# A change to a kernel

A Trainium2 kernel in raw Bass. Each change is traced through the code before it is run; then its result is given, and at the end why.

## The inputs

From the reference program:

~~~python
D_MODEL = 1024
BATCH = 1
SEQ = 1024
DEPTH = 1
CTX_LEN = 256
GRID_W = 64
DN_HEADS = 4
DN_DK = 128
DN_DV = 128
SSM_HEADS = 8
SSM_P = 64
SSM_N = 128
SSM_G = 2
CHUNK = 64
CONV_K = 3
N_EXPERTS = 16
EC_CAPACITY_FACTOR = 2
D_EXPERT = 512
EPS = 1e-6
DN_QK = DN_HEADS * DN_DK
DN_VW = DN_HEADS * DN_DV
SSM_DI = SSM_HEADS * SSM_P
SSM_BC = SSM_G * SSM_N
D_MIX = DN_VW + SSM_DI
CONV_SPLITS = (DN_QK, DN_QK, DN_VW, SSM_DI, SSM_BC, SSM_BC)
CONV_CH = sum(CONV_SPLITS)
REST_SPLITS = (DN_VW, SSM_DI, 2 * DN_HEADS, 2 * DN_HEADS, 2 * SSM_HEADS)
D_IN_PROJ = CONV_CH + sum(REST_SPLITS)
kernel_name = "hybrid_dit_deltanet_ssd_ecmoe"
_drawn_inputs = setup_inputs
def setup_inputs(seed: int = 0) -> dict:
    key = jax.random.key(seed)
    ks = jax.random.split(key, 24)
    f32 = jnp.float32
    def nrm(k, shape, scale):
        return jax.random.normal(k, shape, f32) * scale
    def a_log(k, shape):
        return jnp.log(jax.random.uniform(k, shape, f32, 1.0, 16.0))
    def dt_bias(k, shape):
        dt = jnp.exp(jax.random.uniform(k, shape, f32, float(np.log(1e-3)), float(np.log(1e-1))))
        return dt + jnp.log(-jnp.expm1(-dt))
    return {
        "x": nrm(ks[0], (BATCH, SEQ, D_MODEL), 1.0),
        "c": nrm(ks[1], (BATCH, D_MODEL), 1.0),
        "ctx": nrm(ks[2], (BATCH, CTX_LEN, D_MODEL), 1.0),
        "c_ctx": nrm(ks[3], (D_MODEL,), 1.0),
        "ada_w": nrm(ks[4], (DEPTH, D_MODEL, 6 * D_MODEL), 0.3 * D_MODEL ** -0.5),
        "ada_b": nrm(ks[5], (DEPTH, 6 * D_MODEL), 0.02),
        "norm_g": 1.0 + nrm(ks[6], (DEPTH, 4, D_MODEL), 0.1),
        "w_in": nrm(ks[7], (DEPTH, D_MODEL, D_IN_PROJ), D_MODEL ** -0.5),
        "conv_w": nrm(ks[8], (DEPTH, CONV_CH, CONV_K, CONV_K), 1.0 / CONV_K),
        "conv_b": nrm(ks[9], (DEPTH, CONV_CH), 0.02),
        "dn_A_log": a_log(ks[10], (DEPTH, 2, DN_HEADS)),
        "dn_dt_bias": dt_bias(ks[11], (DEPTH, 2, DN_HEADS)),
        "dn_norm_g": 1.0 + nrm(ks[12], (DEPTH, DN_DV), 0.1),
        "ssm_A_log": a_log(ks[13], (DEPTH, 2, SSM_HEADS)),
        "ssm_dt_bias": dt_bias(ks[14], (DEPTH, 2, SSM_HEADS)),
        "ssm_D": 1.0 + nrm(ks[15], (DEPTH, SSM_HEADS), 0.1),
        "ssm_norm_g": 1.0 + nrm(ks[16], (DEPTH, SSM_DI), 0.1),
        "w_out": nrm(ks[17], (DEPTH, D_MIX, D_MODEL), D_MIX ** -0.5),
        "router_w": nrm(ks[18], (DEPTH, D_MODEL, N_EXPERTS), D_MODEL ** -0.5),
        "exp_w_gate": nrm(ks[19], (DEPTH, N_EXPERTS, D_MODEL, D_EXPERT), D_MODEL ** -0.5),
        "exp_w_up": nrm(ks[20], (DEPTH, N_EXPERTS, D_MODEL, D_EXPERT), D_MODEL ** -0.5),
        "exp_w_down": nrm(ks[21], (DEPTH, N_EXPERTS, D_EXPERT, D_MODEL), D_EXPERT ** -0.5),
    }
def setup_inputs(seed=0):
    import zlib
    import numpy as np
    out = dict(_drawn_inputs(seed))
    spreads = {}
    factors = {'ctx': 31.077,
     'c_ctx': 33.638,
     'conv_b': 3.783,
     'dn_A_log': 3.173,
     'dn_norm_g': 3.249,
     'ssm_D': 30.134,
     'ssm_A_log': 3.371,
     'ssm_dt_bias': 2.968,
     'ssm_norm_g': 3.802}
    for name, (base, spread) in spreads.items():
        noise = np.random.default_rng([zlib.crc32(name.encode()), seed]).standard_normal(out[name].shape)
        drawn = base * np.exp(spread * noise) if base else spread * noise
        out[name] = jnp.asarray(drawn.astype(out[name].dtype))
    for name, factor in factors.items():
        out[name] = (out[name] * factor).astype(out[name].dtype)
    return out
~~~

## The kernel

This version passes the check below. Parts that the changes do not touch are left out, as marked.

~~~python
from contextlib import ExitStack
import concourse.bass as bass
from concourse import mybir
P = 128
F32 = mybir.dt.float32
U32 = mybir.dt.uint32
ALU = mybir.AluOpType
ACT = mybir.ActivationFunctionType
AX = mybir.AxisListType
EPS = 1e-6
NEG = -1.0e30
def hybrid_block(nc, x, c, ctx, c_ctx, ada_w, ada_b, norm_g, w_in, conv_w, conv_b, dn_A_log, dn_dt_bias,
                 dn_norm_g, ssm_A_log, ssm_dt_bias, ssm_D, ssm_norm_g, w_out, router_w,
                 exp_w_gate, exp_w_up, exp_w_down, out):
    T, D = x.shape[1:]
    TC = ctx.shape[1]
    DN_H, DK, SSM_H, SSM_P, SSM_G, GW = 4, 128, 8, 64, 2, 64
    KD = D // P
# ... lines 19 to 21 left out
    E_N, F = exp_w_gate.shape[1], exp_w_gate.shape[3]
# ... lines 23 to 35 left out
    BL = 32
    NB = P // BL
# ... lines 38 to 54 left out
    with ExitStack() as es:
# ... lines 56 to 58 left out
        def sem(name):
            if name not in sems:
                sems[name] = es.enter_context(nc.semaphore(name))
            return sems[name]
        ident = sb("ident", [P, P])
# ... lines 64 to 96 left out
        def take(n):
            at[0] += n
            assert at[0] <= AREA, at[0]
            return arena[:, at[0] - n:at[0]]
        kT = take(DN_H * TA).rearrange("p (h t) -> p h t", h=DN_H)
        qT = take(DN_H * T).rearrange("p (h t) -> p h t", h=DN_H)
        BT = take(SSM_G * TA).rearrange("p (h t) -> p h t", h=SSM_G)
# ... lines 104 to 159 left out
        ps = [es.enter_context(nc.psum_tensor(f"ps{i}", [P, 512], F32)) for i in range(8)]
# ... lines 161 to 241 left out
        def heads(ap, h=DN_H):
            return ap.rearrange("p (h n) -> p h n", h=h)
# ... lines 244 to 253 left out
        E, AT, Xd, Yd, W, Y, Q, kgT, qgT, QE, ktail, R, U, S = ([] for _ in range(14))
        E8, xdt, xw, hs, ost, XY = ([] for _ in range(6))
        for d in range(2):
            for lst in (W, Y, Q, kgT, qgT):
                lst.append(take(L4).rearrange("p (h n) -> p h n", h=DN_H))
            if d == 1:
                at[0] = W0 + KD * TA + KD * P
                for lst in (E, AT):
                    for _ in range(2):
# ... lines 263 to 273 left out
        for _ in range(2):
# ... lines 275 to 321 left out
        def pe_scan(pe):
            mm = nc.tensor.matmul
            def per_head(out, lhsT, rhs):
                for h in range(DN_H):
                    last = mm(out[:, h * P:(h + 1) * P], lhsT[:, h, :], rhs[:, h, :], start=True, stop=True)
# ... lines 327 to 356 left out
            def solve(step):
# ... lines 358 to 362 left out
                else:
                    rhs = heads(vtok[:, tile_of(step), :])
                per_head(bB[d], Y[d], rhs).then_inc(sem("s_xr"), 1)
            def outputs(step):
# ... lines 367 to 372 left out
                for h in range(DN_H):
                    o = bC[d][:, h * P:(h + 1) * P]
                    mm(o, qgT[d][:, h, :], S[d][:, h, :], start=True, stop=False)
                    last = mm(o, QE[d][:, h, :], U[d][:, h, :], start=False, stop=True)
# ... lines 377 to 382 left out
            def from_state(step):
# ... lines 384 to 387 left out
                for g in range(SSM_G):
                    last = mm(D_[:, g * 256:(g + 1) * 256], CT[:, g, cols(t)],
                              flat(hs[d][:, g * HPG:(g + 1) * HPG, :]), start=True, stop=True)
                last.then_inc(sem("s_fs"), 1)
            def from_chunk(step):
# ... lines 393 to 396 left out
                for h in range(SSM_H):
                    for half in (slice(0, P // 2), slice(P // 2, P)):
                        last = mm(D_[half, h * SSM_P:(h + 1) * SSM_P], E8[d][:, h, half], xdt[d][:, h, :],
                                  start=True, stop=True)
                last.then_inc(sem("s_fc"), 1)
            def to_state(step):
# ... lines 403 to 406 left out
                for g in range(SSM_G):
                    last = mm(D_[:, g * 256:(g + 1) * 256], Btok[:, t, g * P:(g + 1) * P],
# ... lines 409 to 440 left out
        def act_scan(act):
# ... lines 442 to 449 left out
            def scaled_x(step):
# ... lines 451 to 454 left out
                for h in range(SSM_H):
                    last = a(xdt[d][:, h, :], xtok[:, t, h * SSM_P:(h + 1) * SSM_P], ACT.Copy,
                             scale=sp[:, t, d, DN_H + h:DN_H + h + 1])
                last.then_inc(sem("s_xd"), 1)
            def tail_k(step):
# ... lines 460 to 462 left out
                for h in range(DN_H):
                    last = a(ktail[d][:, h, :], ktail[d][:, h, :], ACT.Copy, scale=wtail[:, t, d, h:h + 1])
                last.then_inc(sem("s_kt"), 1)
            def evac(src, dst, step, after, name):
                d, n = step
                act.wait_ge(sem(after[0]), after[1])
                a(flat(dst), src[:], ACT.Copy).then_inc(sem(name), 1)
            for s in range(-2, 2 * NS):
# ... lines 471 to 488 left out
                if lat(own):
# ... lines 490 to 493 left out
                    a(ost[d][:, 0:QK], bC[d][:], ACT.Copy).then_inc(sem("s_o"), 1)
# ... lines 495 to 502 left out
        def dve_scan(dve, link):
# ... lines 504 to 513 left out
            def block_p(step):
                d, n = step
                dve.wait_ge(sem("s_blk"), part(4, step, 2))
                v.tensor_tensor(Y[d], Yd[d], heads(bA[d][:]), ALU.subtract).then_inc(sem("s_py"), 1)
            def block_y(step):
                d, n = step
                dve.wait_ge(sem("s_blk"), part(4, step, 4))
                v.tensor_tensor(Y[d], Y[d], heads(bA[d][:]), ALU.add).then_inc(sem("s_py"), 1)
# ... lines 522 to 546 left out
            def y_off(step):
# ... lines 548 to 551 left out
                v.tensor_tensor(heads(ost[d][:, QK:QK + DI], SSM_H), heads(d_bank("yoff", step)[:], SSM_H),
# ... lines 553 to 592 left out
        def pool_scan(pool):
# ... lines 594 to 616 left out
            def tail_x(step):
# ... lines 618 to 621 left out
                p.tensor_tensor(xw[d], heads(xtok[:, t, :], SSM_H), bc(wtail[:, t, d, SM], SSM_P), ALU.mult)\
# ... lines 623 to 651 left out
        def sp_scan(sp_, last_in):
# ... lines 653 to 663 left out
            def load_at(step):
# ... lines 665 to 669 left out
                for b in range(NB - 1):
                    rows = slice(BL * (b + d), BL * (b + d + 1))
                    cc = slice(BL * (b + 1), P) if d == 0 else slice(0, BL * (b + 1))
                    sp_.dma_start(AT[d][rows, :, cc], kk[rows, :, cc]).then_inc(sem(f"ld_at{d}"), 16)
            def load_xy(step):
# ... lines 675 to 678 left out
                for dst, x_ in ((Xd[d], 0), (Yd[d], 1)):
                    xy = xy_dram[d, x_, t].rearrange("h b (j i) -> b j h i", i=BL)
                    for b in range(NB):
                        rows = slice(BL * b, BL * (b + 1))
# ... lines 683 to 722 left out
            for s in range(-2, 2 * NS):
# ... lines 724 to 726 left out
                if s < 0:
# ... lines 728 to 730 left out
                    continue
# ... lines 732 to 751 left out
        fb = [take(D) for _ in range(2)]
        bb = [take(D) for _ in range(2)]
        zb_ = [take(DI) for _ in range(2)]
        zt_ = [take(QK).rearrange("p (h n) -> p h n", h=DN_H) for _ in range(2)]
        xr = [take(D) for _ in range(2)]
        mixT = [take(D).rearrange("p (k n) -> p k n", k=KD) for _ in range(2)]
        h2 = [take(D) for _ in range(2)]
        h2T = [take(D).rearrange("p (k n) -> p k n", k=KD) for _ in range(2)]
        rowv = take(3 * D).rearrange("p (r n) -> p r n", r=3)
        assert at[0] <= XT0
        at[0] = W0
        wo = take(KD * D).rearrange("p (k n) -> p k n", k=KD)
        x2 = take(NL * D).rearrange("p (t n) -> p t n", t=NL)
        E2, TH = 2 * E_N, T // 2
        affT = take(TH)[0:E2, :]
        row5 = take(D)
        aff = take(NL * E_N).rearrange("p (t n) -> p t n", t=NL)
        sqj = take(D)
# ... lines 770 to 772 left out
        two = take(4 * E2).rearrange("p (r n) -> p r n", r=4)
        pick = take(2 * E_N).rearrange("p (r n) -> p r n", r=2)
        same = take(P)
        idxT = take(E_N).bitcast(U32)
        gateT = take(E_N)
# ... lines 778 to 783 stand in the diff
            wg = take(KD * F).rearrange("p (k n) -> p k n", k=KD)
            wu = take(KD * F).rearrange("p (k n) -> p k n", k=KD)
            wd = take(KF * D).rearrange("p (k n) -> p k n", k=KF)
# ... lines 787 to 793 stand in the diff
        assert at[0] <= W0 + KD * D
        gu_bank = (2, 6)
        LE = 2
        EL = E_N - LE
        yt = x2
        x2r, yr = (xs[EL % NX - 2], xs[EL % NX - 1]), (xs[EL % NX], xs[EL % NX + 1])
# ... lines 800 to 807 stand in the diff
        out_t = out.rearrange("a (t p) d -> (a t) p d", p=P)
        out_rows = out.rearrange("a t d -> (a t) d")
        ORD = [NL // 2 - 1 - t // 2 if t % 2 == 0 else NL // 2 + t // 2 for t in range(NL)]
        def scan_over(eng):
            eng.wait_ge(sem("y_zero"), 32 * NL)
            for d in range(2):
                eng.wait_ge(sem(f"st_o{d}"), 16 * NL)
        def sp_tail(sp_):
# ... lines 816 to 818 left out
            def load(t):
# ... lines 820 to 824 left out
                for dst, src in ((fb[s], scan_dram[0, o]), (bb[s], scan_dram[1, o]), (zb_[s], z_dram[o]),
                                 (zt_[s], zt_dram[:, :, cols(o)].rearrange("h e t -> e h t"))):
                    sp_.dma_start(dst, src).then_inc(sem(f"m_in{s}"), 16)
# ... lines 828 to 841 left out
            sp_.wait_ge(sem("mps"), NL)
            for i in range(2):
                sp_.wait_ge(sem(f"h2_out{i}"), 16 * NL // 2)
            def load_in(e):
                s = e % 2
# ... lines 847 to 863 stand in the diff
            sp_.wait_ge(sem("x2_out"), 16 * NL)
            for t in range(NL):
                sp_.dma_start(yt[:, t, :], y_t[t]).then_inc(sem(f"tile_in{t // 2}"), 16)
            sp_.wait_ge(sem("out"), 16 * NL)
            sp_.wait_ge(sem("out_rows"), 16 * LE)
        def pe_tail(pe):
            mm, tr = nc.tensor.matmul, nc.tensor.transpose
            scan_over(pe)
            for r in range(4):
# ... lines 873 to 876 left out
                for k in range(KD):
                    last = tr(ps[2 * (r % 2) + k // 4][:, (k % 4) * P:(k % 4 + 1) * P], rcol[:, r, k:k + 1].to_broadcast([P, P]),
                              ident[:])
                last.then_inc(sem("rowps"), 1)
            pe.wait_ge(sem("rowv"), 4)
            def back(t):
# ... lines 883 to 886 left out
                for k in range(KD):
                    last = tr(ps[6 + k // 4][:, (k % 4) * P:(k % 4 + 1) * P], h2[s][:, k * P:(k + 1) * P], ident[:])
                last.then_inc(sem("h2ps"), 1)
            def router(t):
# ... lines 891 to 894 left out
                for k in range(KD):
                    last = mm(ps[1][:, 0:E_N], h2T[s][:, k, :], rw[:, k, :], start=(k == 0), stop=(k == KD - 1))
                last.then_inc(sem("logit"), 1)
            for t in range(NL):
# ... lines 899 to 902 left out
                for k in range(KD):
                    last = tr(ps[k // 4][:, (k % 4) * P:(k % 4 + 1) * P], fb[s][:, k * P:(k + 1) * P], ident[:])
# ... lines 905 to 911 left out
                for h in range(2):
                    if t == 0:
                        pe.wait_ge(sem(f"wo_in{h}"), 16)
                    for k in range(KD):
                        last = mm(ps[2 + 2 * s + h][:], mixT[s][:, k, :], wo[:, k, h * 512:(h + 1) * 512],
# ... lines 917 to 924 left out
            for q in range(NL // 2):
                last = tr(ps[2][0:E2, cols(q)], aff[:, 2 * q:2 * q + 2, :].rearrange("p s n -> p (s n)"), ident[:])
            last.then_inc(sem("affps"), 1)
            pe.wait_ge(sem("route"), 3)
            for r, src in enumerate((topv, topf, topvr, topfr)):
                last = tr(ps[0][:, r * E2:(r + 1) * E2], src, ident[0:E2, 0:E2])
# ... lines 931 to 953 stand in the diff
                if e >= 1:
                    pe.wait_ge(sem("hidT"), e)
                for k in range(KF):
                    last = tr(ps[1][:, k * P:(k + 1) * P], hid[e % 2][:, k * P:(k + 1) * P], ident[:])
                last.then_inc(sem("hidps"), 1)
            def down(e):
                s = e % 2
                pe.wait_ge(sem("hidT"), e + 1)
                pe.wait_ge(sem(f"d_in{s}"), 16 * (e // 2 + 1))
                if e >= 1:
                    pe.wait_ge(sem("ye"), e)
                for h in range(2):
                    for k in range(KF):
# ... lines 967 to 979 stand in the diff
                    pe.wait_ge(sem("ye"), EL + 1)
                    for h in range(2):
                        last = mm(ps[gu_bank[EL % 2] + h][:], same, ye[EL % 2][:, h * 512:(h + 1) * 512], start=True, stop=True)
# ... lines 983 to 990 stand in the diff
            a = nc.scalar.activation
            scan_over(act)
            def sqrt_of(src, dst, n, name, c):
                a(dst, src, ACT.Sqrt, scale=1.0 / n, bias=eps1[:]).then_inc(sem(name), c)
            def front(t):
# ... lines 996 to 1007 left out
            def mix_t(t):
# ... lines 1009 to 1012 left out
                for k in range(4):
                    last = a(mixT[s][:, 4 + k, :], ps[1][:, k * P:(k + 1) * P], ACT.Copy,
                             scale=vcols[:, V_SG + k:V_SG + k + 1])
                last.then_inc(sem("mixT"), 1)
            def back_sum(t):
# ... lines 1018 to 1025 left out
                a(sm[s][:, 2:3], sm[s][:, 2:3], ACT.Sqrt, scale=1.0 / D, bias=eps1[:]).then_inc(sem("bsq"), 1)
            def back_x2(t):
                s = t % 2
                act.wait_ge(sem("x2"), t + 1)
                a(sqj[:, 0:D], x2[:, ORD[t], :], ACT.Square, accum_out=sm[s][:, 3:4]).then_inc(sem("bsq"), 1)
                act.wait_ge(sem("bsq"), 5 * t + 4)
                a(sm[s][:, 3:4], sm[s][:, 3:4], ACT.Sqrt, scale=1.0 / D, bias=eps1[:]).then_inc(sem("bsq"), 1)
            def h2_t(t):
# ... lines 1034 to 1037 left out
                for h in range(2):
                    last = a(h2T[s][:, 4 * h:4 * h + 4, :], heads(ps[6 + h][:]), ACT.Copy)
# ... lines 1040 to 1046 left out
                if t + 1 < NL:
                    front(t + 1)
                if 1 <= t <= NL:
                    back_sum(t - 1)
                    back_x2(t - 1)
            act.wait_ge(sem("route"), 1)
# ... lines 1053 to 1063 stand in the diff
                a(rstd[:, i:i + 1], ssq[:, i:i + 1], ACT.Sqrt, scale=1.0 / D, bias=eps1[:]).then_inc(sem("ysq"), 1)
# ... lines 1065 to 1072 stand in the diff
                        tile_root(t)
# ... lines 1074 to 1086 stand in the diff
                act.wait_ge(sem("rows"), i + 1)
                root_of(NL + i, yr[i])
        def dve_tail(dve, link):
            v = nc.vector
            scan_over(dve)
            m = mods[:, :, 0]
# ... lines 1093 to 1098 left out
            def front(t):
# ... lines 1100 to 1102 left out
                link(v.tensor_tensor(heads(bb[s][:, QK:D], SSM_H),
                                     xtok[:, ORD[t], :].rearrange("p (h n) -> p h n", h=SSM_H),
                                     bc(sbc[:, 48:56], SSM_P), ALU.mult))
                link(v.tensor_tensor(fb[s][:, QK:D], fb[s][:, QK:D], bb[s][:, QK:D], ALU.add))
                v.tensor_tensor(fb[s][:, QK:D], fb[s][:, QK:D], zb_[s], ALU.mult).then_inc(sem("merged"), 1)
            def front_r(t):
# ... lines 1109 to 1111 left out
                v.tensor_tensor(heads(fb[s][:, 0:QK]), heads(fb[s][:, 0:QK]), bc(rs[s][:, 0:DN_H], P), ALU.mult)
                v.tensor_tensor(heads(fb[s][:, QK:D], SSM_G), heads(fb[s][:, QK:D], SSM_G),
# ... lines 1114 to 1146 left out
            for r in range(4):
# ... lines 1148 to 1150 left out
                v.tensor_copy(dst[:, 512:D], ps[2 * (r % 2) + 1][:]).then_inc(sem("rowv"), 1)
# ... lines 1152 to 1190 left out
            v.tensor_copy(idxT, pick[:, 1]).then_inc(sem("route"), 1)
            v.tensor_tensor(gateT, va, vb, ALU.max).then_inc(sem("route"), 1)
            dve.wait_ge(sem("route"), 5)
            def scaled(i, src):
                dve.wait_ge(sem("ysq"), 2 * i + 2)
                link(v.reciprocal(rstd[:, i:i + 1], rstd[:, i:i + 1]))
# ... lines 1197 to 1208 stand in the diff
                if 1 <= e < E_N:
                    s = (e - 1) % 2
                    dve.wait_ge(sem("down"), e)
                    if e >= 3:
                        dve.wait_ge(sem("y_sc"), 16 * (e - 2))
                    v.tensor_scalar(ye[s][:, 0:512], ps[4][:], gateT[:, e - 1:e], None, ALU.mult)
                    v.tensor_scalar(ye[s][:, 512:D], ps[5][:], gateT[:, e - 1:e], None, ALU.mult).then_inc(sem("ye"), 1)
            dve.wait_ge(sem("ye"), E_N - 1)
            dve.wait_ge(sem(f"xs_in{EL % NX}"), 16 * (E_N // NX + 1))
            v.tensor_tensor(yr[0], yr[0], ye[EL % 2], ALU.add).then_inc(sem("rows"), 1)
            dve.wait_ge(sem("affps"), 4)
            dve.wait_ge(sem(f"xs_in{EL % NX + 1}"), 16 * (E_N // NX + 1))
            for h in range(2):
                hs_ = slice(h * 512, (h + 1) * 512)
                ins = v.tensor_tensor(yr[1][:, hs_], yr[1][:, hs_], ps[gu_bank[EL % 2] + h][:], ALU.add)
# ... lines 1224 to 1231 left out
            for i in range(LE):
                link(scaled(NL + i, yr[i]))
                dve.wait_ge(sem(f"xs_in{EL % NX - 2 + i}"), 16 * (E_N // NX + 1))
                v.tensor_tensor(yr[i], yr[i], x2r[i], ALU.add).then_inc(sem("fin"), 1)
        def pool_tail(pool):
# ... lines 1237 to 1245 left out
            pool.wait_ge(sem("y_zero"), 32 * NL)
            def gather(e):
                p.indirect_dma_start(xs[e % NX], None, h2_dram,
                                     bass.IndirectOffsetOnAxis(ap=idxT[:, e:e + 1], axis=0))\
                    .then_inc(sem(f"xs_in{e % NX}"), 16)
# ... lines 1251 to 1257 stand in the diff
                pool.wait_ge(sem("fin"), t + 1)
# ... lines 1259 to 1265 stand in the diff
                    for i in range(LE):
                        rows_in(x2r[i], out_rows, EL + i, EL % NX - 2 + i)
                pool.wait_ge(sem("ye"), e + 1)
                if e >= 1:
                    pool.wait_ge(sem("y_sc"), 16 * e)
# ... lines 1271 to 1273 left out
            for i in range(LE):
                rows_in(yr[i], y_dram, EL + i, EL % NX + i)
            for i in range(LE):
                pool.wait_ge(sem(f"xs_in{i}"), 16 * (E_N // NX + 1))
# ... lines 1278 to 1287 left out
        GRP = P // BL
# ... lines 1289 to 1302 left out
        def staged(job):
            n = [0, 0]
            for k, j in enumerate([j for m in range(NM + 1) for j in jobs[m] if j[0] in ("kk", "qk")]):
                if j == job:
                    return k % 2, n[k % 2]
                n[k % 2] += 16 * (1 + NB) if j[0] == "kk" else 16
# ... lines 1309 to 1314 left out
        def _(sp_):
# ... lines 1316 to 1319 left out
            for dst, src in small[N_VROWS:]:
                sp_.dma_start(dst, src).then_inc(sem("small_in"), 16)
            for t in range(NT):
                src = x_t[t] if t < NL else ctx_t[t - NL]
                sp_.dma_start(xall[:, t, :], src).then_inc(sem(f"tile_in{t // 2}"), 16)
# ... lines 1325 to 1331 left out
            def batch_loads():
                for i in range(2):
                    sp_.wait_ge(sem(f"stg_out{i}"), 16 * (1 + NB) * NT // 2)
                sp_.wait_ge(sem("g_out"), 80)
                bd = bd_dram.rearrange("w (d r) (b i) -> w d (r b) i", d=2, i=BL)
                R0 = NL * DN_H * NB
# ... lines 1338 to 1351 left out
            def tokens_out(j):
                m = BY_DVE[j]
                sp_.wait_ge(sem("tok_turned"), j + 1)
                for q in range(NB):
                    rows = slice(BL * q, BL * (q + 1))
                    sp_.dma_start(tok_dram[j, :, rows].rearrange("(b t) f -> t b f", t=BL),
                                  cacc[n_conv(m) % 2][rows, 0:TA].rearrange("t (b f) -> t b f", f=BL))\
                        .then_inc(sem(f"turned_out{j % 2}"), 16)
            def tokens_in(j):
                kind, i = tiles[BY_DVE[j]][1:3]
                sp_.wait_ge(sem(f"turned_out{j % 2}"), 16 * (DN_H // 2 + NB * (j // 2 + 1)))
                sp_.wait_ge(sem("xy_out"), 128)
                src = tok_dram[j].rearrange("(n p) c -> p n c", p=P)
                if kind == "v":
                    if j > 0:
                        sp_.wait_ge(sem("v_in"), 16 * j)
                    sp_.dma_start(vtok[:, :, i * P:(i + 1) * P], src).then_inc(sem("v_in"), 16)
                else:
                    sp_.dma_start(xtok[:, :, i * P:(i + 1) * P], src).then_inc(sem("loaded"), 16)
            for m in range(NM):
# ... lines 1372 to 1381 left out
                for kind, i, part in (jobs[mj] if mj >= 0 else []):
# ... lines 1383 to 1396 left out
                    elif kind == "kk":
# ... lines 1398 to 1400 left out
                        for b in range(NB):
                            rows = slice(BL * b, BL * (b + 1))
                            sp_.dma_start(kb_dram[i, :, b].rearrange("h (j i) -> j h i", i=BL),
                                          heads(stage[st])[rows, :, rows]).then_inc(sem(f"stg_out{st}"), 16)
# ... lines 1405 to 1422 left out
        def _(pool):
# ... lines 1424 to 1429 left out
            p.memset(ident[:], 0.0).then_inc(sem("c1"), 1)
# ... lines 1431 to 1435 left out
            p.affine_select(out=ident[:], in_=ident[:], compare_op=ALU.not_equal, fill=1.0,
# ... lines 1437 to 1468 left out
            upper, lower = [[-1, BL], [1, BL]], [[1, BL], [-1, BL]]
# ... lines 1470 to 1480 left out
        def _(pe):
            mm, tr = nc.tensor.matmul, nc.tensor.transpose
            pe.wait_ge(sem("c1"), 6)
            pe.wait_ge(sem("small_in"), 16 * len(small))
            nc.tensor.transpose(ps[0][:, 0:NV], vrows, ident[0:NV, 0:NV]).then_inc(sem("vT"), 1)
# ... lines 1486 to 1488 left out
            def mod_cols(rows, j0, j1, bank):
                pe.wait_ge(sem("vcols"), rows)
                for j in range(j0, j1):
                    last = mm(bank[:, 2 * j:2 * j + 2], mrow[:, j * P:(j + 1) * P], fold[:, 0:2], start=True, stop=True)
                last.then_inc(sem("vT"), 1)
            def ada(b):
# ... lines 1495 to 1497 left out
                for k in range(KD):
                    rows = slice(BL * (k % GRP), BL * (k % GRP + 1))
                    last = mm(ps[2 + b % 2][rows, :], spad[:, k, :], aring[b % 3][:, k, :], start=(k < GRP), stop=(k >= KD - GRP))
# ... lines 1501 to 1503 left out
            def x_turned(g):
                t0, nt = XG[g]
                pe.wait_ge(sem("xn"), t0 + nt)
                for k in range(KD):
# ... lines 1508 to 1512 left out
                    for i in range(nt):
                        last = tr(ps[XB[n % len(XB)]][:, i * P:(i + 1) * P], xall[:, t0 + i, k * P:(k + 1) * P], ident[:])
# ... lines 1515 to 1523 left out
            for k in range(KD):
# ... lines 1525 to 1528 left out
                for gi, (o, w) in enumerate(parts_of(0)):
                    last = mm(ps[gi][:, 0:w], wring[1][:, k, :], hT[:, k, o:o + w], start=(k == 0), stop=(k == KD - 1))
# ... lines 1531 to 1534 left out
            for bank, (o, w) in zip((ps[6], ps[7], ps[5][:, 256:512]), parts_of(0)):
                for k in range(KD):
                    rows = slice(BL * (k % GRP), BL * (k % GRP + 1))
                    last = mm(bank[rows, 0:w], wring[0][:, k, 0:NGATE], hT[:, k, o:o + w], start=(k < GRP), stop=(k >= KD - GRP))
            last.then_inc(sem("w_used"), 1)
            def do_jobs(m, which):
                for job in jobs[m][which]:
# ... lines 1542 to 1546 left out
                    if kind == "gates":
                        pe.wait_ge(sem("head_a"), 2 + 2 * KD + KD // 2 + 1)
                        for t in range(NT):
                            last = mm(bank[:, t * NGATE:(t + 1) * NGATE], graw[:, cols(t)], fold, start=True, stop=True)
                    elif kind == "sums":
                        pe.wait_ge(sem("g_dve"), 4)
                        pe.wait_ge(sem("c1"), N_C1)
                        for d in range(2):
                            mm(bank[:, d * NT * GD:(d + 1) * NT * GD], cum_mask[:, d, :], ga[:, :, d, :], start=True, stop=True)
                        last = mm(bank[:, 240:480], ones[:], ga[:].rearrange("p t d g -> p (t d g)"), start=True, stop=True)
                    elif kind == "grow" and i == 0:
                        pe.wait_ge(sem("g_act"), 5)
                        for k, src in enumerate((G, eG)):
                            for half in range(2):
                                last = tr(bank[0:NT * GD, (2 * k + half) * P:(2 * k + half + 1) * P],
                                          src[:, half * NT // 2:(half + 1) * NT // 2].rearrange("p t d g -> p (t d g)"),
                                          ident[:])
                    elif kind == "grow":
                        pe.wait_ge(sem("g_dve"), 11)
                        for w in range(2):
                            last = tr(bank[0:NT * 2 * DN_H, cols(w)], bd2[:, w].rearrange("p d t h -> p (d t h)"), ident[:])
                    elif kind == "kn":
                        src = (sqk, sqq)[i]
                        pe.wait_ge(sem("aux_used"), AUX[("ssq", (M_K3, M_Q3)[i], 0)] + 1)
                        for h in range(DN_H):
                            last = mm(bank[:, 0:P], src[:, cols(h)], ident[:], start=(h == 0), stop=(h == DN_H - 1))
                    elif kind == "ssq":
# ... lines 1574 to 1576 left out
                        for t in range(nt):
                            c, q = divmod(t, GRP)
                            at_ = PICK - (DN_H * c + tiles[i][2])
                            last = mm(bank[q * BL:(q + 1) * BL, 0:P], pickone[:, at_:at_ + BL], ctmp[:, cols(t)],
                                      start=(c == 0), stop=(t + GRP >= nt))
                    elif kind == "tok":
                        pe.wait_ge(sem("silu"), n_conv(i) + 1)
                        src = BT[:, tiles[i][2], :] if tiles[i][1] == "B" else ctmp
                        t0, nt = XG[part]
                        for q in range(nt):
                            last = tr(bank[:, cols(q)], src[:, cols(t0 + q)], ident[:])
                    elif kind == "ztok":
                        pe.wait_ge(sem("zact"), n_z(i) + 1)
                        for q in range(4):
                            last = tr(bank[:, cols(q)], zbuf[z_slot(i)][:, cols(4 * part + q)], ident[:])
                    elif kind == "ktok":
                        pe.wait_ge(sem("silu"), i + 1)
                        t0, nt = XG[part]
                        for q in range(nt):
                            last = tr(bank[:, cols(q)], kT[:, i, cols(t0 + q)], ident[:])
                    elif kind == "kk":
                        pe.wait_ge(sem("silu"), DN_H)
                        for h in range(DN_H):
                            last = mm(bank[:, cols(h)], kT[:, h, cols(i)], kT[:, h, cols(i)], start=True, stop=True)
                    elif kind == "qk":
                        pe.wait_ge(sem("silu"), n_conv(M_Q3) + 1)
                        for h in range(DN_H):
                            last = mm(bank[:, cols(h)], kT[:, h, cols(i)], qT[:, h, cols(i)], start=True, stop=True)
                    elif kind == "cb":
                        pe.wait_ge(sem("silu"), n_conv(M_Z0))
                        for q in range(2):
                            for g in range(SSM_G):
                                last = mm(bank[:, cols(2 * q + g)], BT[:, g, cols(2 * i + q)], CT[:, g, cols(2 * i + q)],
                                          start=True, stop=True)
                    elif kind == "late":
                        pe.wait_ge(sem("late"), NLB // 4 * (i + 1))
                        for q in range(8):
                            last = mm(bank[:, q:q + 1], lsum[(4 * i + q // 2) % 8][:, (q % 2) * P:(q % 2 + 1) * P], ones[:, 0:1],
# ... lines 1615 to 1618 left out
            for m in range(NM + 1):
                if 1 <= m < NM:
# ... lines 1621 to 1623 left out
                    for gi, (o, w) in enumerate(parts_of(m)):
                        for k in range(KD):
                            last = mm(ps[3 * (m % 2) + gi][:, 0:w], wring[(m + 1) % NW][:, k, :],
# ... lines 1627 to 1642 left out
        def _(act):
            a = nc.scalar.activation
            for dst, src in small[:N_VROWS]:
                act.dma_start(dst, src).then_inc(sem("small_in"), 16)
# ... lines 1647 to 1651 left out
            for t in range(NT):
# ... lines 1653 to 1656 left out
                nc.scalar.activation(rstd[:, t:t + 1], ssq[:, t:t + 1], ACT.Sqrt, scale=1.0 / D, bias=eps1[:])\
                    .then_inc(sem("rms"), 1)
            for g, (t0, nt) in list(enumerate(XG))[1:]:
                for k in range(KD):
                    n = g * KD + k
                    act.wait_ge(sem("vT"), 2 + n + 1)
                    a(hT[:, k, t0 * P:(t0 + nt) * P], ps[XB[n % len(XB)]][:, 0:nt * P], ACT.Copy).then_inc(sem("head_a"), 1)
# ... lines 1664 to 1684 left out
            def take_tile(m):
                if m < NM and is_conv(m):
# ... lines 1687 to 1692 left out
                    if tiles[m][3]:
                        a(cin_c[ci % 2][:, 1:1 + TC], ps[3 * (m % 2) + 2][:, 0:TC], ACT.Copy).then_inc(sem("cin_c"), 1)
                    for gi in range(2):
                        last = a(cin_l[ci % 2][:, 1 + 8 * gi:9 + 8 * gi, 1:1 + GW],
                                 ps[3 * (m % 2) + gi][:].rearrange("p (r c) -> p r c", c=GW), ACT.Copy)
# ... lines 1698 to 1714 left out
            def take_jobs(m):
                for job in jobs[m]:
# ... lines 1717 to 1720 left out
                    if kind == "gates":
                        last = a(gates[:], bank[:, 0:NT * NGATE].rearrange("p (t g) -> p t g", g=NGATE), ACT.Copy)
                    elif kind == "sums":
                        a(G[:], bank[:, 0:240].rearrange("p (d t g) -> p t d g", d=2, g=GD), ACT.Copy)
                        last = a(gb[:].rearrange("p t d g -> p (t d g)"), bank[:, 240:480], ACT.Copy)
                    elif kind == "grow" and i == 0:
                        last = a(gst, bank[0:NT * GD, :], ACT.Copy)
                    elif kind == "grow":
                        last = a(bst, bank[0:NT * 2 * DN_H, 0:2 * P], ACT.Copy)
                    elif kind == "kn":
# ... lines 1731 to 1735 left out
                        else:
                            last = a(epq.rearrange("p (c q) h -> p q c h", c=2), lat_, ACT.Copy)
                    elif kind == "tok":
# ... lines 1739 to 1742 left out
                        last = a(dst[:, t0:t0 + nt, tile_cols(i, P)],
                                 bank[:, 0:nt * P].rearrange("p (t c) -> p t c", c=P), ACT.Copy)
                    elif kind == "ztok":
# ... lines 1746 to 1749 left out
                        last = a(ztok[i == NM - 1][:, 4 * part:4 * part + 4, :], heads(bank[:]), ACT.Copy)
                    elif kind == "ssq":
                        if i == M_Q3 - DN_H + 1:
                            act.wait_ge(sem("turned_out0"), 32)
                        last = a(((sqk if tiles[i][1] == "k" else sqq))[:, tile_cols(i, P)], bank[:, 0:P], ACT.Copy)
                    elif kind == "ktok":
# ... lines 1756 to 1758 left out
                        last = a(kst[i % 2][:, t0:t0 + nt, :], bank[:, 0:nt * P].rearrange("p (t c) -> p t c", c=P), ACT.Copy)
                    elif kind in ("kk", "qk"):
# ... lines 1761 to 1763 left out
                        last = a(stage[st], bank[:], ACT.Copy)
                    elif kind == "cb":
                        last = a(BT[:, :, cols(2 * i, 2)].rearrange("p g (q n) -> p q g n", q=2),
                                 bank[:].rearrange("p (q g n) -> p q g n", q=2, g=SSM_G), ACT.Copy)
                    elif kind == "late":
                        last = a(mods[:, 2 * KD + 8 * i:2 * KD + 8 * (i + 1), 0], bank[:, 0:8], ACT.Copy)
# ... lines 1770 to 1781 left out
            for m in range(NM + 1):
# ... lines 1783 to 1785 left out
                if m >= 1 and is_conv(m - 1):
                    mm = m - 1
                    col, kind, i, has_ctx = tiles[mm]
                    w = TA if has_ctx else T
                    act.wait_ge(sem("conv"), n_conv(mm) + 1)
# ... lines 1791 to 1794 left out
                    ins = a(dst, cacc[n_conv(mm) % 2][:, 0:w], ACT.Silu, bias=bcol)
                    if kind in ("k", "q"):
                        ins.then_inc(sem("silu_kq"), 1)
                        act.wait_ge(sem("silu_kq"), n_kq(mm) + 1)
# ... lines 1799 to 1804 left out
                if m == 0:
                    act.wait_ge(sem("w_used"), 2)
                    for bank, (o, w) in zip((ps[6], ps[7], ps[5][:, 256:512]), parts_of(0)):
                        last = a(graw[:, o:o + w], bank[:, 0:w], ACT.Copy)
# ... lines 1809 to 1820 left out
        def _(dve):
# ... lines 1822 to 1919 left out
            def keys_scaled():
# ... lines 1921 to 1930 left out
                for d in range(2):
                    for w, src in enumerate((beta[:, :, d, :], G[:, :, d, 0:DN_H])):
                        v.tensor_copy(bd2[:, w, d], src).then_inc(sem("g_dve"), 1)
            dve.wait_ge(sem("taps_in"), 32)
            def conv(m):
# ... lines 1936 to 1944 left out
                if m - 2 in BY_DVE:
                    j = BY_DVE.index(m - 2)
                    dve.wait_ge(sem(f"turned_out{j % 2}"), 16 * (DN_H // 2 + NB * (j // 2 + 1)))
# ... lines 1948 to 2055 left out
~~~

## The check

Each version is built for the chip and then run in the instruction-level simulator with its race detector on. The run must end, and the outputs must be finite and agree with the reference within bounds. A version can fail by a data race, a semaphore race, a deadlock, NaN or inf, wrong values, a read of memory that it has not written, or a refusal by the build. The simulator fills memory that was never written with NaN and refuses most reads of bytes that still belong to an earlier tile.

## Change 1, to the kernel above

~~~diff
--- before.py
+++ after.py
@@ -778,6 +778,7 @@
         rcol = take(4 * KD).rearrange("p (r k) -> p r k", r=4)
         sq, rs, sm = ([take(8) for _ in range(2)] for _ in range(3))
         lmax = take(NL)
+        xt = [take(D) for _ in range(2)]
         at[0] = 0
         ew = []
         for _ in range(2):
@@ -787,7 +788,7 @@
             ew.append((wg, wu, wd))
         NX = 4
         xs = [take(D) for _ in range(NX)]
-        xsT = [take(D).rearrange("p (k n) -> p k n", k=KD) for _ in range(2)]
+        xsT = [take(D) for _ in range(2)]
         hid = [take(F) for _ in range(2)]
         hidT = [take(F).rearrange("p (k n) -> p k n", k=KF) for _ in range(2)]
         ye = [take(D) for _ in range(2)]
@@ -800,8 +801,8 @@
         assert NX == 4 and EL % NX == 2
         N_FIRST = 3
         wo_k = w_out.rearrange("a (k p) n -> (a p) k n", p=P)
-        wg_e = exp_w_gate.rearrange("a e (k p) n -> (a e) p k n", p=P)
-        wu_e = exp_w_up.rearrange("a e (k p) n -> (a e) p k n", p=P)
+        wg_e = exp_w_gate.rearrange("a e (r k i) n -> (a e) r i k n", r=NB, i=BL)
+        wu_e = exp_w_up.rearrange("a e (r k i) n -> (a e) r i k n", r=NB, i=BL)
         wd_e = exp_w_down.rearrange("a e (k p) n -> (a e) p k n", p=P)
         h2_t = h2_dram.rearrange("(t p) d -> t p d", p=P)
         y_t = y_dram.rearrange("(t p) d -> t p d", p=P)
@@ -847,17 +848,32 @@
                 for j, src in enumerate((wg_e, wu_e)):
                     if e >= 2:
                         sp_.wait_ge(sem("gu"), 2 * (e - 2) + j + 1)
-                    sp_.dma_start(ew[s][j], src[e]).then_inc(sem(f"gu_in{s}"), 16)
+                    for r in range(NB):
+                        sp_.dma_start(ew[s][j][r * BL:(r + 1) * BL], src[e, r]).then_inc(sem(f"gu_in{s}"), 16)
             def load_down(e):
                 if e >= 2:
                     sp_.wait_ge(sem("down"), e - 1)
                 sp_.dma_start(ew[e % 2][2], wd_e[e]).then_inc(sem(f"d_in{e % 2}"), 16)
+            def turned_in(e):
+                sp_.wait_ge(sem("xsps"), e + 1)
+                if e >= 2:
+                    sp_.wait_ge(sem("gu"), 2 * (e - 1))
+                for b in range(NB):
+                    for r in range(NB):
+                        sp_.dma_start(xsT[e % 2][r * BL:(r + 1) * BL, b * 256:(b + 1) * 256],
+                                      xt[e % 2][b * BL:(b + 1) * BL, r * 256:(r + 1) * 256]).then_inc(sem("xsT"), 16)
             load_in(0)
             for e in range(E_N):
                 if e == 0:
                     sp_.wait_ge(sem("logit"), NL)
                     sp_.wait_ge(sem("y_zero"), 32 * NL)
+                    load_in(1)
+                    load_down(0)
+                    turned_in(0)
+                    turned_in(1)
+                    continue
                 if e + 1 < E_N:
+                    turned_in(e + 1)
                     load_in(e + 1)
                 load_down(e)
             sp_.wait_ge(sem("y_sc"), 16 * EL)
@@ -931,23 +947,16 @@
             last.then_inc(sem("affps"), 1)
             pe.wait_ge(sem("route"), 5)
             tr(ps[1][:, 0:P], pick[:, 1, E_N - 1:E_N].to_broadcast([P, P]), ident[:]).then_inc(sem("affps"), 1)
-            def xs_half(e, h):
-                if h == 0:
-                    pe.wait_ge(sem(f"xs_in{e % NX}"), 16 * (e // NX + 1))
-                if 2 * e + h >= 1:
-                    pe.wait_ge(sem("xsT"), 2 * e + h)
-                for k in range(KD // 2):
-                    last = tr(ps[0][:, k * P:(k + 1) * P], xs[e % NX][:, (4 * h + k) * P:(4 * h + k + 1) * P], ident[:])
-                last.then_inc(sem("xsps"), 1)
             def gate_up(e, j):
                 s = e % 2
                 if j == 0:
-                    pe.wait_ge(sem("xsT"), 2 * e + 2)
-                    pe.wait_ge(sem(f"gu_in{s}"), 32 * (e // 2 + 1))
+                    pe.wait_ge(sem("xsT"), 16 * NB * NB * (e + 1))
+                    pe.wait_ge(sem(f"gu_in{s}"), 32 * NB * (e // 2 + 1))
                     if e >= 2:
                         pe.wait_ge(sem("hid"), e - 1)
                 for k in range(KD):
-                    last = mm(ps[gu_bank[s] + j][:], xsT[s][:, k, :], ew[s][j][:, k, :], start=(k == 0), stop=(k == KD - 1))
+                    turned = xsT[s][:, k::KD]
+                    last = mm(ps[gu_bank[s] + j][:], turned, ew[s][j][:, k, :], start=(k == 0), stop=(k == KD - 1))
                 last.then_inc(sem("gu"), 1)
             def hid_transposed(e):
                 pe.wait_ge(sem("hid"), e + 1)
@@ -967,13 +976,9 @@
                         last = mm(ps[4 + h][:], hidT[s][:, k, :], ew[s][2][:, k, h * 512:(h + 1) * 512],
                                   start=(k == 0), stop=(k == KF - 1))
                 last.then_inc(sem("down"), 1)
-            xs_half(0, 0)
-            xs_half(0, 1)
             for e in range(-1, E_N):
                 if e + 1 < E_N:
                     gate_up(e + 1, 0)
-                if e + 2 < E_N:
-                    xs_half(e + 2, 0)
                 if e >= 0:
                     hid_transposed(e)
                 if e == E_N - 1:
@@ -983,8 +988,6 @@
                     last.then_inc(sem("affps"), 1)
                 if e + 1 < E_N:
                     gate_up(e + 1, 1)
-                if e + 2 < E_N:
-                    xs_half(e + 2, 1)
                 if e >= 0:
                     down(e)
         def act_tail(act):
@@ -1053,11 +1056,6 @@
             a(aff, aff, ACT.Exp).then_inc(sem("lexp"), 1)
             act.wait_ge(sem("affps"), 1)
             a(affT, ps[2][0:E2, :], ACT.Copy).then_inc(sem("lexp"), 1)
-            def xs_copy(e, h):
-                act.wait_ge(sem("xsps"), 2 * e + h + 1)
-                if e >= 2 and h == 0:
-                    act.wait_ge(sem("gu"), 2 * e - 2)
-                a(xsT[e % 2][:, 4 * h:4 * h + 4, :], heads(ps[0][:]), ACT.Copy).then_inc(sem("xsT"), 1)
             def root_of(i, src):
                 a(sqj, src, ACT.Square, accum_out=ssq[:, i:i + 1]).then_inc(sem("ysq"), 1)
                 act.wait_ge(sem("ysq"), 2 * i + 1)
@@ -1065,8 +1063,6 @@
             def tile_root(t):
                 act.wait_ge(sem(f"tile_in{t // 2}"), 64)
                 root_of(t, yt[:, t, :])
-            xs_copy(0, 0)
-            xs_copy(0, 1)
             for e in range(E_N + 1):
                 if e == E_N:
                     for t in range(N_FIRST):
@@ -1074,13 +1070,9 @@
                 if e < E_N:
                     act.wait_ge(sem("gu"), 2 * e + 1)
                     a(hid[e % 2], ps[gu_bank[e % 2]][:], ACT.Silu).then_inc(sem("sg"), 1)
-                if e + 1 < E_N:
-                    xs_copy(e + 1, 0)
                 if e >= 1:
                     act.wait_ge(sem("hidps"), e)
                     a(hidT[(e - 1) % 2], heads(ps[1][:]), ACT.Copy).then_inc(sem("hidT"), 1)
-                if e + 1 < E_N:
-                    xs_copy(e + 1, 1)
             for t in range(N_FIRST, NL):
                 tile_root(t)
             for i in range(LE):
@@ -1197,12 +1189,22 @@
                 return v.scalar_tensor_tensor(src, src, rstd[:, i:i + 1], row5, ALU.mult, ALU.mult)
             dve.wait_ge(sem("affps"), 3)
             v.tensor_scalar(same, ps[1][:, 0:P], pick[:, 1, EL:EL + 1], None, ALU.is_equal)
+            def rows_turned(e):
+                dve.wait_ge(sem(f"xs_in{e % NX}"), 16 * (e // NX + 1))
+                if e >= 2:
+                    dve.wait_ge(sem("xsT"), 16 * NB * NB * (e - 1))
+                v.transpose(xt[e % 2].rearrange("p (r j k) -> p r k j", r=NB, k=KD),
+                            xs[e % NX].rearrange("p (r k j) -> p r k j", r=NB, k=KD)).then_inc(sem("xsps"), 1)
+            rows_turned(0)
+            rows_turned(1)
             for e in range(E_N + 1):
                 if e < E_N:
                     s = e % 2
                     dve.wait_ge(sem("sg"), e + 1)
                     dve.wait_ge(sem("gu"), 2 * e + 2)
                     v.tensor_tensor(hid[s], hid[s], ps[gu_bank[s] + 1][:], ALU.mult).then_inc(sem("hid"), 1)
+                if e + 2 < E_N:
+                    rows_turned(e + 2)
                 if e == E_N - 1:
                     for t in range(N_FIRST):
                         scaled(t, yt[:, t, :]).then_inc(sem("fin"), 1)
@@ -1251,7 +1253,7 @@
             for e in range(NX):
                 gather(e)
             def rows_in(dst, src, e, k):
-                pool.wait_ge(sem("xsps"), 2 * (E_N - NX + k + 1))
+                pool.wait_ge(sem("xsps"), E_N - NX + k + 1)
                 p.indirect_dma_start(dst, None, src, bass.IndirectOffsetOnAxis(ap=idxT[:, e:e + 1], axis=0))\
                     .then_inc(sem(f"xs_in{k}"), 16)
             def added(t):
@@ -1259,7 +1261,7 @@
                 pool.dma_start(out_t[t], yt[:, t, :], accum_op=ALU.add).then_inc(sem("out"), 16)
             for e in range(EL):
                 if 1 <= e <= E_N - NX:
-                    pool.wait_ge(sem("xsps"), 2 * e)
+                    pool.wait_ge(sem("xsps"), e)
                     gather(e + NX - 1)
                 if e == EL - 1:
                     pool.wait_ge(sem("x2_out"), 16 * NL)
~~~

### Trace

1. Hunks in order.
 - `xt`: two [P, D] buffers after `lmax`.
 - `xsT`: now flat [P, 1024], two buffers.
 - `wg_e`/`wu_e`: contraction rows regrouped as (r k i), r=4, k=8, i=32.
 - SP: `load_in` uses four DMAs per matrix on `gu_in{s}`; new `turned_in` issues 16 DMAs on `sem("xsT")`; the loop has a special e=0.
 - PE: `xs_half` removed (bank ps[0], `xsps`); `gate_up` has new counts and operand `xsT[s][:, k::KD]`.
 - Act: `xs_copy` removed.
 - DVE: new `rows_turned`, a 32x32 block transpose from `xs` to `xt`, incrementing `xsps`.
 - Pool: `xsps` thresholds halved.

2. Is the layout right? Input column d = r*256+k*32+j, with token b*32+i on its partition. The Trainium skill says that the Vector transpose turns 32x32 blocks independently. The output view `"p (r j k) -> p r k j"` puts the turned element at xt[b*32+j, r*256+i*8+k]. The DMA moves block (b, r) to xsT[r*32+j, b*256+i*8+k]. Column k+8*m is then token m = b*32+i, and partition r*32+j holds d = r*256+k*32+j. The weight view puts row r*256+k*32+i on partition r*32+i at index k. The contraction matches for k=0, 3 and 7. `k::KD` gives 128 columns for every k, ending at 1016+k, at most 1023.

3. Are the operands legal? The transpose reads and writes SBUF only, both fp32, with three free dims. The stationary operand steps 8 elements along the free dim, and its partitions come from dim 0. The DMA slices are [32, 256] blocks, whose partitions also come from dim 0. Nothing here is refused by a printed rule. `xt` adds 8 KiB per partition; the start of that region and AREA stand in left-out lines, so the total cannot be formed.

4. Weight counts: eight DMAs of 16 give 128 per expert on `gu_in{s}`, and `32 * NB * (e // 2 + 1)` is 128, 256, ..., 1024. A next load on the same parity waits for `gu` of expert e-2, which follows the PE wait for that expert's full count. Those counts are unambiguous.

5. Reuse of `xs`: `gather(e + NX - 1)` overwrites slot (e-1)%4 and waits `xsps` >= e, reached when `rows_turned(e-1)` ends. For e=1 it is slot 0 and count 1; for e=12 it is slot 3 and count 12. `rows_in` with k=0 waits 13, the end of expert 12 in slot 0; with k=3 it waits 16. These close.

6. Reuse of `xsT`: `turned_in(e)` waits `gu` >= 2*(e-1), meaning both products of expert e-2. For e=2 it is 2; for e=15 it is 28. The read of `xt` is covered by `xsps` >= e+1. This closes.

7. Does removing the Act copies drop an order? Act's copy of ps[2] into `affT` used to precede `xsT` on the Act queue. Now `gate_up(0, 0)` writing ps[2] follows the DMA, which follows `rows_turned(0)`, the gather, and `idxT`. The routing that fills `idxT` starts from `affT`; its lines are left out, but PE's own `route` wait of 5 comes after it. ps[0] loses its only users in this loop.

8. Is there a cycle? SP issues loads 0 and 1, then turns 0 and 1, whose `xsps` come from DVE before its loop. At SP e=1, `turned_in(2)` needs `xsps` 3, given at DVE e=0 after `hid(0)`, which needs only `gate_up(0)`. In the middle, `turned_in(8)` at SP e=7 needs `rows_turned(8)` at DVE e=6, after `gate_up(6)`, whose loads SP issued at e=5. Gather 8 is issued at Pool e=5, after `ye` >= 5, which DVE gives at e=5. The last, `turned_in(15)` at e=14, follows DVE e=13. No cycle appears.

9. Is the count on `xsT` unambiguous? Each `turned_in` adds 16*16 = 256. SP issues `turned_in(0)` and `turned_in(1)` one after the other. The second's only effective wait is `xsps` >= 2, and `rows_turned(1)` contains no `xsT` wait because `if e >= 2:` skips it. So 32 DMAs, worth 512, can be in flight on one semaphore.

10. PE then waits `xsT` >= `16 * NB * NB * (e + 1)` = 256 for e=0. Could increments of `turned_in(1)` help meet it? The Trainium skill says that completion is not FIFO per issuing engine, and that two DMAs in flight sharing one semaphore can fill each other's count, with one semaphore per in-flight slot needed. With, say, 240 from expert 0 and 16 from expert 1, the wait passes while a block of xsT[0] is missing. SP's queue order does not repair this.

11. The same count guards `xt`: `rows_turned(2)` waits 256 and overwrites xt[0], while a DMA of expert 0 may still be reading it. Is it ordered otherwise? DVE has passed `gu` >= 2, but that rests on PE's ambiguous wait of 256, so nothing independent closes it.

12. Does it recur? At e=1 PE waits 512 while `turned_in(2)` may already have been issued: it needs `xsps` 3 and `gu` 2, neither of which proves expert 1 landed. So 768 can be outstanding at a wait for 512. The old `xsT` was incremented by Act in queue order and had no such ambiguity. Elsewhere the kernel splits by parity (`d_in{s}`) or waits before the next issue (`v_in`), neither of which is done here.

13. Weighing: layout, weights, bank use and progress close. The fault is structural: the first `gate_up` wait at 256 on `xsT` can be met by different sets of DMA increments. The possible stale reads of `xsT` and overwrite of `xt` are consequences of that same wait. The forecast is a semaphore race at the wait on `xsT`, with the unseen space total as a lesser risk.

Verdict before the run: it fails with a semaphore race (chance of passing: 9 in 100).

### Result

The version failed with a semaphore race.

~~~text
SemaphoreRace: PE (I-5004) waits for semaphore $177 xsT >= 256, which can be met by SP (I-867) (incremented it to 16), SP (I-868) (incremented it to 32), SP (I-869) (incremented it to 48), SP (I-870) (incremented it to 64), SP (I-871) (incremented it to 80), SP (I-872) (incremented it to 96), SP (I-873) (incremented it to 112), SP (I-874) (incremented it to 128), SP (I-875) (incremented it to 144), SP (I-876) (incremented it to 160), SP (I-877) (incremented it to 176), SP (I-878) (incremented it to 192), SP (I-879) (incremented it to 208), SP (I-880) (incremented it to 224), SP (I-881) (incremented it to 240), SP (I-882) (incremented it to 256) and also by SP (I-870) (incremented it to 64), SP (I-871) (incremented it to 80), SP (I-872) (incremented it to 96), SP (I-873) (incremented it to 112), SP (I-874) (incremented it to 128), SP (I-875) (incremented it to 144), SP (I-876) (incremente
~~~

## Trying a fix

Step 10 found this: the printed sets for PE's `xsT >= 256` start at I-867 and at I-870, so the second omits I-867 to I-869; the message is cut. A repair needs one semaphore per `xsT` buffer, also for the DVE wait of step 11.

~~~diff
--- before.py
+++ after.py
@@ -862,5 +862,5 @@
                     for r in range(NB):
                         sp_.dma_start(xsT[e % 2][r * BL:(r + 1) * BL, b * 256:(b + 1) * 256],
-                                      xt[e % 2][b * BL:(b + 1) * BL, r * 256:(r + 1) * 256]).then_inc(sem("xsT"), 16)
+                                      xt[e % 2][b * BL:(b + 1) * BL, r * 256:(r + 1) * 256]).then_inc(sem(f"xsT{e % 2}"), 16)
             load_in(0)
             for e in range(E_N):
@@ -951,5 +951,5 @@
                 s = e % 2
                 if j == 0:
-                    pe.wait_ge(sem("xsT"), 16 * NB * NB * (e + 1))
+                    pe.wait_ge(sem(f"xsT{s}"), 16 * NB * NB * (e // 2 + 1))
                     pe.wait_ge(sem(f"gu_in{s}"), 32 * NB * (e // 2 + 1))
                     if e >= 2:
@@ -1193,5 +1193,5 @@
                 dve.wait_ge(sem(f"xs_in{e % NX}"), 16 * (e // NX + 1))
                 if e >= 2:
-                    dve.wait_ge(sem("xsT"), 16 * NB * NB * (e - 1))
+                    dve.wait_ge(sem(f"xsT{e % 2}"), 16 * NB * NB * (e // 2))
                 v.transpose(xt[e % 2].rearrange("p (r j k) -> p r k j", r=NB, k=KD),
                             xs[e % NX].rearrange("p (r k j) -> p r k j", r=NB, k=KD)).then_inc(sem("xsps"), 1)
~~~

Each parity now counts 256 per expert, from 256 to 2048. The next `turned_in` of a parity waits for `gu` of expert e-2, which follows PE's full wait, and for `xsps`, which follows the DVE wait, so no uncounted increment is unordered. One more semaphore is taken than before. The main risk is a fault that the race hid: wrong values from the transposed layout, or an overlap of `xt` with an earlier buffer. A pass is likely. Chance of passing: 83 in 100.

The patched version passed the check.

The pass confirms that the parity counts on `xsT0` and `xsT1` close the race, and that the turned layout gives the right values in the simulator; the patched version was not run on a chip. The patch cures the fault: no wait is added, and the turns of two neighbouring experts may still be in flight together. A second semaphore was not the only repair: SP could instead have waited for the earlier expert's full count before the next `turned_in`, as `v_in` does, and given up that overlap. The DVE hunk was not tested alone.

## Why change 1 failed

A wait for at least a count of DMA increments is safe from an uncounted increment only when that increment is ordered after the wait or after the increments that the wait counted. The DMA page of the Trainium skill gives the ground: completion is not FIFO per issuing engine, so one semaphore is needed per in-flight slot. It records stale reads on trn2 from this pattern in one test program, so a chip could read stale data here; this kernel was not run there. Before the change, Act's copies incremented `xsT` in queue order.

The trace in hindsight. The trace's verdict was right, and by the reported cause. Steps 9 and 10 decided it. One figure in step 12 is too high: 768 is the total issued by then, but `turned_in(2)` needs `gu` 2, which follows PE's wait for 256, so at most 512 can still be outstanding; the ambiguity it points to stands.

Step 7 rested on left-out routing lines, and step 3 left the space total open. The patched version keeps the layout, `xt`, the operands and the other orders of steps 2 to 8, so its pass settles these for the simulator. Step 11, the overwrite of `xt[0]` behind the DVE wait, is a second consequence of the same semaphore. The printed part of the message does not name it, and the patched version removes it with `16 * NB * NB * (e // 2)` on the parity semaphore.

To carry over. When engine copies are replaced by DMAs that keep one counting semaphore, check that the next group is issued after the wait on the earlier group's count, or after the earlier group's DMAs have all landed. If neither order holds, the count does not identify which DMAs landed.
